# A change to a kernel

A Trainium2 kernel in raw Bass for eight cores. Each change is traced through the code before it is run; then its result is given, and at the end why.

## The inputs

From the reference program:

~~~python
D_MODEL = 1024
BATCH = 8
SEQ = 2048
DEPTH = 1
ATTN_HEADS = 8
QK_NOPE_DIM = 64
QK_ROPE_DIM = 32
QK_HEAD_DIM = QK_NOPE_DIM + QK_ROPE_DIM
V_HEAD_DIM = 64
Q_LORA_RANK = D_MODEL // 4
KV_LORA_RANK = D_MODEL // 8
ROPE_THETA = 10000.0
Q_BLOCK = 128
ATTN_WIDTH = ATTN_HEADS * V_HEAD_DIM
SSM_HEADS = 8
SSM_HEAD_DIM = 64
SSM_INNER = SSM_HEADS * SSM_HEAD_DIM
SSM_GROUPS = 2
SSM_STATE = 128
SSM_CONV = 5
SSM_CHUNK = 128
SSM_CONV_CH = SSM_INNER + 2 * SSM_GROUPS * SSM_STATE
D_MIX = ATTN_WIDTH + SSM_INNER
D_FF = 4 * D_MODEL
EPS = 1e-6
IN_SPLITS = (Q_LORA_RANK, KV_LORA_RANK, QK_ROPE_DIM, SSM_INNER, SSM_CONV_CH, 2 * SSM_HEADS)
IN_WIDTH = Q_LORA_RANK + KV_LORA_RANK + QK_ROPE_DIM + SSM_INNER + SSM_CONV_CH + 2 * SSM_HEADS
def setup_inputs(seed: int = 0) -> dict:
    key = jax.random.key(seed)
    ks = jax.random.split(key, 24)
    f32 = jnp.float32
    def nrm(k, shape, fan_in):
        return jax.random.normal(k, shape, f32) * (fan_in ** -0.5)
    def gain(k, shape):
        return 1.0 + 0.02 * jax.random.normal(k, shape, f32)
    x = jax.random.normal(ks[0], (BATCH, SEQ, D_MODEL), f32)
    positions = (jnp.arange(SEQ, dtype=jnp.int32)[None, :]
                 + jax.random.randint(ks[1], (BATCH, 1), 0, 4096, dtype=jnp.int32))
    a_log_fwd = jnp.log(jax.random.uniform(ks[13], (DEPTH, SSM_HEADS), f32, 1.0, 16.0))
    a_log_bwd = jnp.log(jax.random.uniform(ks[14], (DEPTH, SSM_HEADS), f32, 1.0, 16.0))
    def dt_bias(k):
        dt = jnp.exp(jax.random.uniform(k, (DEPTH, SSM_HEADS), f32, np.log(1e-3), np.log(1e-1)))
        return dt + jnp.log(-jnp.expm1(-dt))
    return {
        'x': x,
        'positions': positions,
        'ln_mix_g': gain(ks[2], (DEPTH, D_MODEL)),
        'w_in': nrm(ks[3], (DEPTH, D_MODEL, IN_WIDTH), D_MODEL),
        'q_a_norm_g': gain(ks[4], (DEPTH, Q_LORA_RANK)),
        'w_uq': nrm(ks[5], (DEPTH, Q_LORA_RANK, ATTN_HEADS * QK_HEAD_DIM), Q_LORA_RANK),
        'kv_a_norm_g': gain(ks[6], (DEPTH, KV_LORA_RANK)),
        'w_ukv': nrm(ks[7], (DEPTH, KV_LORA_RANK, ATTN_HEADS * (QK_NOPE_DIM + V_HEAD_DIM)), KV_LORA_RANK),
        'q_norm_g': gain(ks[8], (DEPTH, QK_HEAD_DIM)),
        'k_norm_g': gain(ks[9], (DEPTH, QK_HEAD_DIM)),
        'attn_out_norm_g': gain(ks[10], (DEPTH, ATTN_WIDTH)),
        'conv_w': nrm(ks[11], (DEPTH, SSM_CONV, 1, SSM_CONV_CH), SSM_CONV),
        'conv_b': 0.02 * jax.random.normal(ks[12], (DEPTH, SSM_CONV_CH), f32),
        'a_log_fwd': a_log_fwd,
        'a_log_bwd': a_log_bwd,
        'dt_bias_fwd': dt_bias(ks[15]),
        'dt_bias_bwd': dt_bias(ks[16]),
        'd_skip': gain(ks[17], (DEPTH, SSM_HEADS)),
        'ssm_norm_g': gain(ks[18], (DEPTH, SSM_INNER)),
        'w_out': nrm(ks[19], (DEPTH, D_MIX, D_MODEL), D_MIX),
        'ln_mlp_g': gain(ks[20], (DEPTH, D_MODEL)),
        'w_mlp_up': nrm(ks[21], (DEPTH, D_MODEL, D_FF), D_MODEL),
        'w_mlp_down': nrm(ks[22], (DEPTH, D_FF, D_MODEL), D_FF),
    }
~~~

## The kernel

This version passes the check below. Parts that the changes do not touch are left out, as marked.

~~~python
import math
from contextlib import ExitStack
import numpy as np
import concourse.bass as bass
import concourse.mybir as mybir
from concourse.bass_utils import run_bass_kernel_spmd
F32 = mybir.dt.float32
BF16 = mybir.dt.bfloat16
I32 = mybir.dt.int32
AF = mybir.ActivationFunctionType
ALU = mybir.AluOpType
AX = mybir.AxisListType
S = 2048
D = 1024
NT = 16
EPS = 1e-6
IN_W = 1968
C_LNMIX, C_LNMLP, C_QA, C_KVA, C_GK, C_GQ, C_GATT, C_GSSM, C_CONVB, C_CONVW, NCOL = 0, 8, 16, 18, 19, 20, 21, 29, 33, 41, 81
B_DTB, B_ALOG, B_DSKIP, B_GQR, B_GKR, B_INVF, NBC = 0, 16, 32, 40, 72, 104, 120
NEG = -30000.0
MAGIC = 12582912.0
TWO_PI = 2.0 * math.pi
C1 = 6.28125
C2 = TWO_PI - C1
def build_nc():
    nc = bass.Bass("TRN2", target_bir_lowering=False)
    x_d = nc.dram_tensor("x", [S, D], F32, kind="ExternalInput").ap()
    pos_d = nc.dram_tensor("pos", [128, NT], I32, kind="ExternalInput").ap()
    pcol_d = nc.dram_tensor("pcol", [128, NCOL], F32, kind="ExternalInput").ap()
    pbc_d = nc.dram_tensor("pbc", [128, NBC], F32, kind="ExternalInput").ap()
    cb_d = nc.dram_tensor("cb", [2, D], F32, kind="ExternalInput").ap()
    w_in_d = nc.dram_tensor("w_in", [D, IN_W], F32, kind="ExternalInput").ap()
    w_uq_d = nc.dram_tensor("w_uq", [256, 768], F32, kind="ExternalInput").ap()
    w_ukv_d = nc.dram_tensor("w_ukv", [128, 1024], F32, kind="ExternalInput").ap()
    w_out_d = nc.dram_tensor("w_out", [D, D], F32, kind="ExternalInput").ap()
    w_up_d = nc.dram_tensor("w_up", [D, 4096], F32, kind="ExternalInput").ap()
    w_dn_d = nc.dram_tensor("w_dn", [4096, D], F32, kind="ExternalInput").ap()
    out_d = nc.dram_tensor("out", [S, D], F32, kind="ExternalOutput").ap()
    T, A, V, G, Y = nc.tensor, nc.scalar, nc.vector, nc.gpsimd, nc.sync
    with ExitStack() as es:
        sem = lambda name: es.enter_context(nc.semaphore(name))
        sb = lambda name, shape, dt=F32: es.enter_context(nc.sbuf_tensor("s_" + name, shape, dt))
        s_a, s_v, s_g = sem("a_own"), sem("v_own"), sem("g_own")
        own = {"a": 0, "v": 0, "g": 0}
        def a_then(ins):
            own["a"] += 1
            ins.then_inc(s_a, 1)
            A.wait_ge(s_a, own["a"])
        def v_then(ins):
            own["v"] += 1
            ins.then_inc(s_v, 1)
            V.wait_ge(s_v, own["v"])
        def g_then(ins):
            own["g"] += 1
            ins.then_inc(s_g, 1)
            G.wait_ge(s_g, own["g"])
        def bc(ap, n, axis, shape):
            return ap.unsqueeze(axis).to_broadcast(shape)
# ... lines 59 to 61 left out
        ident_b = sb("ident_b", [128, 128], BF16)
# ... lines 63 to 65 left out
        QT = sb("QT", [128, 4, 8, 512], BF16)
        hT = sb("hT", [128, 8, S], BF16)
        BIG = sb("BIG", [128, 2, NT, 512])
        BIGb = BIG[:].bitcast(BF16)
        KT = BIGb[0:96, 1].rearrange("p a b -> p (a b)").rearrange("p (h s) -> p h s", s=S)
# ... lines 71 to 73 left out
        Y.dma_start(out=pcol[:], in_=pcol_d).then_inc(d_par, 16)
        Y.dma_start(out=pbc[:], in_=pbc_d).then_inc(d_par, 16)
        Y.dma_start(out=posi[:], in_=pos_d).then_inc(d_par, 16)
        PAR = 48
        g_then(G.memset(ident_f, 1.0))
        g_then(G.affine_select(out=ident_f, in_=ident_f, pattern=[[1, 128]], compare_op=ALU.is_equal,
                               fill=0.0, base=0, channel_multiplier=-1))
# ... lines 81 to 84 left out
        CONST = 4
        def tk(t):
            return slice(t * 128, (t + 1) * 128)
        def xs(c):
            return BIGb[:, 0, c, 0:512]
        def bct(i, c):
            return BIGb[:, 0, c, 512 + i * 128:512 + (i + 1) * 128]
        def zact(c):
            return BIGb[:, 1, c, 0:512]
        def prevb(c):
            return BIGb[:, 1, c, 512:1024]
        def b_tm(g, c):
            return QT[:, 2 + c // 8, 4 + c % 8 // 2, c % 2 * 256 + g * 128:c % 2 * 256 + (g + 1) * 128]
# ... lines 98 to 100 left out
        with ExitStack() as ph:
            sbp = lambda name, shape, dt=F32: ph.enter_context(nc.sbuf_tensor("s_" + name, shape, dt, side="right"))
            Vt = sbp("Vt", [128, NT, 8, 65], BF16)
            wB = sbp("wB", [128, 8, 1040], BF16)
            with ExitStack() as ph2:
                sb2 = lambda name, shape, dt=F32: ph2.enter_context(nc.sbuf_tensor("s_" + name, shape, dt))
                ps2 = lambda name, shape, dt=F32: ph2.enter_context(nc.psum_tensor("p_" + name, shape, dt))
# ... lines 108 to 153 left out
                def sp1():
                    for t in range(NT):
                        if t >= 3:
                            Y.wait_ge(g_xn, t - 2)
                        Y.dma_start(out=xt[t % 3][:], in_=x_d[tk(t), :]).then_inc(d_x[t % 3], 16)
                def pool_set():
                    for dc in range(8):
                        G.dma_start(out=wA[:, dc, :], in_=w_in_d[dc * 128:(dc + 1) * 128, 0:416]).then_inc(d_wA, 16)
                    G.dma_start(out=wuq[:], in_=w_uq_d.rearrange("(c p) n -> p c n", p=128)).then_inc(d_wq, 16)
                    G.dma_start(out=wukv[:], in_=w_ukv_d).then_inc(d_wq, 16)
# ... lines 164 to 176 left out
                def dve_wq():
                    V.wait_ge(d_wq, 32)
                    V.tensor_tensor(wuq[:], wuq[:], bc(pcol[:, C_QA:C_QA + 2], 768, 2, [128, 2, 768]), ALU.mult).then_inc(v_wq, 1)
                    V.tensor_scalar(wukv[:], wukv[:], pcol[:, C_KVA:C_KVA + 1], None, ALU.mult).then_inc(v_wq, 1)
# ... lines 181 to 362 left out
                def pool1():
# ... lines 364 to 373 left out
                    for step in range(NT + 7):
# ... lines 375 to 414 left out
                        if 0 <= t < NT:
                            S_ = st[:, t, :]
# ... lines 417 to 431 left out
            sbS = lambda name, shape, dt=F32: phS.enter_context(nc.sbuf_tensor("s_" + name, shape, dt))
# ... lines 433 to 436 left out
            PREP = sbS("PREP", [128, 4, 256])
            TAB = sbS("TAB", [128, 3232])
# ... lines 439 to 454 left out
            with ExitStack() as ph3:
                sb3 = lambda name, shape, dt=F32: ph3.enter_context(nc.sbuf_tensor("s_" + name, shape, dt, side="right"))
                ps3 = lambda name, shape, dt=F32: ph3.enter_context(nc.psum_tensor("p_" + name, shape, dt))
                NPL, NPT = 3, 6
# ... lines 459 to 463 left out
                PT = [sb3(f"PT{i}", [128, 512], BF16) for i in range(NPT)]
# ... lines 465 to 480 left out
                N_IT = 4 * 8 * NT
                STEPS = N_IT + 32
                CC = (4, 5, 6, 7, 0, 1, 2, 3)
                OFF = 16
                PACE = [("D", t, 0, 0) for t in range(NT)]
# ... lines 486 to 489 left out
                def conv_ps(i, j):
                    return psX if i == 7 and j % 2 == 1 else psC
                PR = 484
                def beside(step):
                    return PACE[step - OFF] if 0 <= step - OFF < len(PACE) else ("", 0, 0, 0)
                def at(step, first, every, n):
                    k, r = divmod(step - first, every)
                    return k if r == 0 and 0 <= k < n else None
                def split(i):
                    return i // 128, i // 16 % 8, i % 16
# ... lines 500 to 623 left out
                def dve_conv():
                    V.tensor_scalar(cw2[:].rearrange("p k c -> p (k c)"), pcol[:, C_CONVW:C_CONVW + 40], 0.5, None, ALU.mult).then_inc(v_brow, 1)
                    V.wait_ge(d_cb, 16)
                    v_then(V.tensor_scalar(brow[:], cbr, 0.5, None, ALU.mult))
                    V.wait_ge(g_m2, 1)
                    v_then(V.tensor_scalar(cbh, brow[:], m2[:, 0:1], None, ALU.mult))
                    V.scalar_tensor_tensor(brow[:], cbr, 0.5, cbh, ALU.mult, ALU.subtract).then_inc(v_brow, 1)
                def sp2():
                    Y.wait_ge(v_QT, NT)
                    Y.wait_ge(a_KT, NT)
                    Y.dma_start(out=cbr, in_=cb_d).then_inc(d_cb, 16)
# ... lines 635 to 734 left out
                def pool2():
# ... lines 736 to 754 left out
                    g_then(G.tensor_tensor(ident3[:], ident_b[:, 0:32], ident_b[:, 32:64], ALU.add))
                    G.tensor_tensor(ident3[:], ident3[:], ident_b[:, 64:96], ALU.add).then_inc(g_set, 1)
                    for qc in range(4):
                        G.wait_ge(v_ssa, qc + 1)
# ... lines 759 to 774 left out
        wo = phO.enter_context(nc.sbuf_tensor("s_wo", [128, 8, D], BF16, side="right"))
        t1 = sbS("t1", [128, 2, 512])
        ss6 = sbS("ss6", [128, NT])
        rl = [t1[:].rearrange("p a b -> p (a b)").bitcast(BF16)[:, 512 * i:512 * (i + 1)] for i in range(2)]
        NFG = 8
        U_N = 12
        d_wo, v_wo = sem("d_wo"), sem("v_wo")
        d_wup, d_wdn = [sem("d_wup0"), sem("d_wup1")], [sem("d_wdn0"), sem("d_wdn1")]
        a_hT6, p_u, a_rl, g_act, p_dn, v_acc, d_out = sem("a_hT6"), sem("p_u"), sem("a_rl"), sem("g_act"), sem("p_dn"), sem("v_acc"), sem("d_out")
        with ExitStack() as ps_all:
            psn = lambda name, shape, dt=F32: ps_all.enter_context(nc.psum_tensor("p_" + name, shape, dt))
            ps_z = [psn(f"ps_z{i}", [128, 512]) for i in range(2)]
            ps_y = psn("ps_y", [128, 512])
            ps_yo = psn("ps_yo", [128, 512])
            ps_st = psn("ps_st", [128, 512])
# ... lines 790 to 793 left out
            def wup0(dc):
                return QT[:, dc // 4, 4 + dc % 4, :]
            def wdn0(fc, half):
                return QT[:, 2 + fc // 2, 4 + fc % 2 * 2 + half, :]
            def actT(fc, tb):
                return QT[:, tb, fc, :]
            def load_wup0(fg):
                for a in range(2):
                    G.dma_start(out=QT[:, a, 4:8, :], in_=w_up_d[a * 512:(a + 1) * 512, fg * 512:(fg + 1) * 512].rearrange("(c p) f -> p c f", p=128)).then_inc(d_wup[0], 16)
            def load_wdn0(fg):
                for a in range(2):
                    G.dma_start(out=QT[:, 2 + a, 4:8, :].rearrange("p (c h) n -> p c (h n)", h=2),
                                in_=w_dn_d[fg * 512 + a * 256:fg * 512 + (a + 1) * 256, :].rearrange("(c p) n -> p c n", p=128)).then_inc(d_wdn[0], 16)
            def gains_up(fg):
                sl = fg % 2
                V.wait_ge(d_wup[sl], (32, 16)[sl] * (fg // 2 + 1))
                for dc in range(8):
                    w = wup0(dc) if sl == 0 else wup1[:, dc, :]
                    V.tensor_scalar(w, w, pcol[:, C_LNMLP + dc:C_LNMLP + dc + 1], None, ALU.mult).then_inc(v_gup, 1)
            def relu(iu):
                A.wait_ge(p_u, iu + 1)
                if iu >= 2:
                    A.wait_ge(g_act, iu - 1)
                A.activation(rl[iu % 2], psU[iu % 4][:], AF.Relu).then_inc(a_rl, 1)
            def square(iu):
                G.wait_ge(a_rl, iu + 1)
                if iu >= 16:
                    G.wait_ge(p_dn, 32 * (iu // 16 - 1) + 8 * (iu // 4 % 4 + 1))
                G.tensor_tensor(actT(iu % 4, iu // 4 % 4), rl[iu % 2], rl[iu % 2], ALU.mult).then_inc(g_act, 1)
            with ExitStack() as ph5:
                sb5 = lambda name, shape, dt=F32: ph5.enter_context(nc.sbuf_tensor("s_" + name, shape, dt))
# ... lines 825 to 838 left out
                xn6 = [TABb[:, 2080 + 1024 * i:3104 + 1024 * i] for i in range(2)]
                h8 = lambda ap: ap.rearrange("p (h d) -> p h d", d=64)
                p_t4, a_tr, p_z, a_z, p_cb, a_cb = sem("p_t4"), sem("a_tr"), sem("p_z"), sem("a_z"), sem("p_cb"), sem("a_cb")
                g_xw, p_st, v_sm, v_st, a_pv = sem("g_xw"), sem("p_st"), sem("v_sm"), sem("v_st"), sem("a_pv")
                p_zz, a_e = [sem("p_zzf"), sem("p_zzb")], [sem("a_ef"), sem("a_eb")]
                v_M, g_xd, p_y, p_yo, v_t1, g_ts, v_u = [sem("v_M0"), sem("v_M1")], sem("g_xd"), sem("p_y"), sem("p_yo"), sem("v_t1"), sem("g_ts"), sem("v_u")
                g_yg, a_sq5, g_r5, a_yn, p_tr, a_mx = sem("g_yg"), sem("a_sq5"), sem("g_r5"), sem("a_yn"), sem("p_tr"), sem("a_mx")
                d_x6, p_o, v_xa = [sem("d_x6_0"), sem("d_x6_1")], [sem("p_o0"), sem("p_o1")], [sem("v_xa0"), sem("v_xa1")]
                a_xs, g_xn6, p_t6, v_e6, v_r6, v_gup = sem("a_xs"), sem("g_xn6"), sem("p_t6"), sem("v_e6"), sem("v_r6"), sem("v_gup")
                NB = NT - 1
                def pool_xw(n):
                    d_, c = (1, NT - 1 - n) if n < NB else (0, n - NB)
                    if n >= 2:
                        G.wait_ge(p_st, n - 1)
                    G.tensor_tensor(h8(xsw[n % 2][:]), h8(xs(c)), bc(wsb[:, d_, c, :], 64, 2, [128, 8, 64]), ALU.mult).then_inc(g_xw, 1)
                def pe_st(n):
                    c = NT - 1 - n if n < NB else n - NB
                    ps = ps_yo if n < NB and n % 2 == 1 else ps_st
                    T.wait_ge(g_xw, n + 1)
                    if n < NB and n >= 2:
                        T.wait_ge(v_st, n - 1)
                    if n >= NB:
                        T.wait_ge(v_st, n)
                    for g in range(2):
                        ins = T.matmul(ps[:, g * 256:(g + 1) * 256], lhsT=b_tm(g, c), rhs=xsw[n % 2][:, g * 256:(g + 1) * 256], start=True, stop=True)
                    ins.then_inc(p_st, 1)
                def dve_sm(n):
                    d_, c = (1, NT - 1 - n) if n < NB else (0, n - NB)
                    if n == 0 or n == NB:
                        return
                    V.wait_ge(v_st, n)
                    if n >= 2:
                        V.wait_ge(a_pv, n - 1)
                    V.tensor_tensor(h8(state[n % 2][:]), h8(state[(n - 1) % 2][:]), bc(cdec[:, d_, c, :], 64, 2, [128, 8, 64]), ALU.mult).then_inc(v_sm, 1)
                def dve_sa(n):
                    ps = ps_yo if n < NB and n % 2 == 1 else ps_st
                    V.wait_ge(p_st, n + 1)
                    if n == 0 or n == NB:
                        if n > 0:
                            V.wait_ge(a_pv, n - 1)
                        V.tensor_copy(state[n % 2][:], ps[:]).then_inc(v_st, 1)
                    else:
                        V.wait_ge(v_sm, n if n < NB else n - 1)
                        V.tensor_tensor(state[n % 2][:], state[n % 2][:], ps[:], ALU.add).then_inc(v_st, 1)
                def act_pv(n):
                    A.wait_ge(v_st, n + 1)
                    if n < NB:
                        A.copy(prevb(NT - 2 - n), state[n % 2][:]).then_inc(a_pv, 1)
                    else:
                        c = n - NB
                        if c >= 2:
                            A.wait_ge(p_yo, 2 * c)
                        A.copy(prevf[c % 2], state[n % 2][:]).then_inc(a_pv, 1)
                def pe_t4(n):
                    half, g = 1 - n // 2, n % 2
                    if n >= 2:
                        T.wait_ge(a_tr, n - 1)
                    for k in range(8):
                        ins = T.transpose(ps_z[n % 2][:].bitcast(BF16)[:, tk(k)], bct(g, 8 * half + k), ident_b[:])
                    ins.then_inc(p_t4, 1)
                def act_t4(n):
                    half, g = 1 - n // 2, n % 2
                    A.wait_ge(p_t4, n + 1)
                    A.copy(QT[:, 2 + half, 4:8, :].rearrange("p j (e k) -> p (j e) k", k=256)[:, :, g * 128:(g + 1) * 128],
                           ps_z[n % 2][:].bitcast(BF16).rearrange("p (t k) -> p t k", k=128)).then_inc(a_tr, 1)
                def pe_z(t):
                    if t >= 2:
                        T.wait_ge(a_z, t - 1)
                    for dc in range(8):
                        ins = T.matmul(ps_o6[t % 2][:], lhsT=hT[:, dc, tk(t)], rhs=QT[:, dc // 4, 4 + dc % 4, :], start=dc == 0, stop=dc == 7)
                    ins.then_inc(p_z, 1)
                def act_z(t):
                    A.wait_ge(p_z, t + 1)
                    A.activation(zact(t), ps_o6[t % 2][:], AF.Silu).then_inc(a_z, 1)
                def pe_cb(n):
                    q, g = divmod(n, 2)
                    T.wait_ge(a_tr, 4) if n < 2 else T.wait_ge(a_cb, n - 1)
                    for k in range(4):
                        ins = T.matmul(ps_z[g][:, tk(k)], lhsT=bct(g, 4 * q + k), rhs=bct(2 + g, 4 * q + k), start=True, stop=True)
                    ins.then_inc(p_cb, 1)
                def act_cb(n):
                    q, g = divmod(n, 2)
                    A.wait_ge(p_cb, n + 1)
                    A.wait_ge(p_z, 4 * q + 4)
                    A.copy(hT[:, g, q * 512:(q + 1) * 512], ps_z[g][:]).then_inc(a_cb, 1)
                ZST = 6
                def sp5():
                    Y.wait_ge(v_mixE, 8)
                    for t in range(NT):
                        if t >= 2:
                            Y.wait_ge(v_xa[0], t - 1)
                            Y.wait_ge(v_xa[1], t - 1)
                        Y.dma_start(out=xt6[t % 2][:], in_=x_d[tk(t), :]).then_inc(d_x6[t % 2], 16)
                def pe4():
                    T.wait_ge(a_E, N_IT)
                    T.wait_ge(v_si, 32)
                    T.wait_ge(g_wz, 8)
                    pe_t4(0)
                    pe_t4(1)
# ... lines 938 to 953 left out
                    def Z(d_, g, c):
                        if not 0 <= c < NT:
                            return
                        if c == 0 and g == 0:
                            T.wait_ge(a_cb, 8)
                            T.wait_ge(g_set, 5)
                        else:
                            T.wait_ge(a_e[d_], 2 * c + g)
                        zz, b, r = ps_z[d_], d_ * 4 + c // 4, c % 4 * 8 + g * 4
                        z3 = zz[:].rearrange("p (h l) -> p h l", l=128)
                        T.matmul(z3, lhsT=ident_b[:], rhs=bc(nmask[:, d_, :], 4, 1, [128, 4, 128]), start=True, stop=False, skip_group_check=True)
                        T.matmul(z3, lhsT=neguT3[:, b, :], rhs=bc(ident3[0:96, r:r + 4], 128, 2, [96, 4, 128]), start=False, stop=False, skip_group_check=True)
                        for hl in range(4):
                            ins = T.matmul(zz[:, tk(hl)], lhsT=ident3[0:96, r + hl:r + hl + 1].to_broadcast([96, 128]), rhs=acsT3[:, b, :],
                                           start=False, stop=hl == 3, skip_group_check=True)
                        ins.then_inc(p_zz[d_], 1)
                    def O(half, t):
                        if not 0 <= t < NT:
                            return
                        T.wait_ge(a_mx, t + 1)
                        if t == 0:
                            T.wait_ge(a_z, NT)
                            T.wait_ge(v_wo, 4)
                            T.wait_ge(v_mixE, 8)
                        else:
                            T.wait_ge(v_xa[half], t)
                        cs = slice(half * 512, (half + 1) * 512)
                        for j in range(4):
                            T.matmul(ps_o6[half][:], lhsT=QT[:, t // 4, j, tk(t % 4)], rhs=wo[:, j, cs], start=j == 0, stop=False)
                        for j in range(4):
                            ins = T.matmul(ps_o6[half][:], lhsT=mixs[t % 4][:, j, :], rhs=wo[:, 4 + j, cs], start=False, stop=j == 3)
                        ins.then_inc(p_o[half], 1)
                    def TR(c):
                        if not 0 <= c < NT:
                            return
                        T.wait_ge(a_yn, c + 1)
                        if c > 0:
                            T.wait_ge(a_mx, c)
                        if c > 2:
                            T.wait_ge(a_hT6, c - 2)
                        for j in range(4):
                            ins = T.transpose(ps_tr[:, tk(j)], ynb[c % 2][:, tk(j)], ident_b[:])
                        ins.then_inc(p_tr, 1)
                    def T6(t):
                        if not 0 <= t < NT:
                            return
                        T.wait_ge(g_xn6, t + 1)
                        T.wait_ge(a_mx, min(t + 3, NT))
                        if t > 0:
                            T.wait_ge(a_hT6, t)
                        for dc in range(8):
                            ins = T.transpose(ps_tr[:, tk(dc)], xn6[t % 2][:, tk(dc)], ident_b[:])
                        ins.then_inc(p_t6, 1)
                    def YO(g, c):
                        if not 0 <= c < NT:
                            return
                        if c == 0 and g == 0:
                            T.wait_ge(v_st, NB)
                            T.wait_ge(a_pv, NB)
                        if 2 * c + g > 0:
                            T.wait_ge(v_t1, 2 * c + g)
                        if c > 0:
                            T.wait_ge(a_pv, NB + c)
                        for d_ in range(2):
                            if (c, d_) in ((0, 0), (NT - 1, 1)):
                                continue
                            prev = prevf[(c - 1) % 2] if d_ == 0 else prevb(c)
                            ins = T.matmul(ps_yo[:, d_ * 256:(d_ + 1) * 256], lhsT=bct(2 + g, c), rhs=prev[:, g * 256:(g + 1) * 256], start=True, stop=True)
                        ins.then_inc(p_yo, 1)
                    def Y_(g, c):
                        if not 0 <= c < NT:
                            return
                        T.wait_ge(v_M[g], c + 1)
                        T.wait_ge(g_xd, c + 1)
                        if g == 0 and c > 0:
                            T.wait_ge(v_u, c)
                        T.matmul(ps_y[:, g * 256:(g + 1) * 256], lhsT=ident_b[:], rhs=xsd[c % 2][:, g * 256:(g + 1) * 256], start=True, stop=False, skip_group_check=True)
                        for hl in range(4):
                            h = g * 4 + hl
                            for d_ in range(2):
                                ins = T.matmul(ps_y[:, h * 64:(h + 1) * 64], lhsT=Mt[g][:, d_ * 4 + hl, :], rhs=xs(c)[:, h * 64:(h + 1) * 64], start=False,
                                               stop=hl == 3 and d_ == 1, skip_group_check=True)
                        ins.then_inc(p_y, 1)
                    def U(iu):
                        tb, fc = divmod(iu, 4)
                        if iu == 0:
                            T.wait_ge(a_e[0], 2 * NT)
                            T.wait_ge(v_gup, 8)
                        if iu == 1:
                            T.wait_ge(a_e[1], 2 * NT)
                        if iu == 2:
                            T.wait_ge(v_t1, 2 * NT)
                        if iu == 3:
                            T.wait_ge(v_u, NT)
                        if iu >= 4:
                            T.wait_ge(a_rl, iu - 3)
                        T.wait_ge(a_hT6, 4 * tb + 4)
                        for dc in range(8):
                            ins = T.matmul(psU[iu % 4][:], lhsT=wup0(dc)[:, tk(fc)], rhs=hT[:, dc, tb * 512:(tb + 1) * 512], start=dc == 0, stop=dc == 7)
                        ins.then_inc(p_u, 1)
                    for s in range(NT + 7):
                        Z(0, 0, s)
                        Z(1, 0, s)
                        O(0, s - 4)
                        YO(0, s - 1)
                        Z(0, 1, s)
                        Y_(0, s - 1)
                        TR(s - 3)
                        if 0 <= s - 1 < NB:
                            pe_st(NB + s - 1)
                        YO(1, s - 1)
                        Z(1, 1, s)
                        O(1, s - 4)
                        T6(s - 5)
                        Y_(1, s - 1)
                        if 0 <= s - NT - 1 < U_N // 2:
                            U(2 * (s - NT - 1))
                            U(2 * (s - NT - 1) + 1)
                    for iu in range(U_N, 16):
                        U(iu)
                def act4():
# ... lines 1075 to 1089 left out
                    def E(d_, g, c):
                        if not 0 <= c < NT:
                            return
                        A.wait_ge(p_zz[d_], 2 * c + g + 1)
                        if c > 0:
                            A.wait_ge(v_M[g], c)
                        A.activation(Et[g][:, d_ * 4:d_ * 4 + 4, :].rearrange("p h l -> p (h l)"), ps_z[d_][:], AF.Exp).then_inc(a_e[d_], 1)
                    def SQ(c):
                        if not 0 <= c < NT:
                            return
                        A.wait_ge(g_yg, c + 1)
                        if c >= 2:
                            A.wait_ge(p_tr, c - 1)
                        for g in range(2):
                            cs = slice(g * 256, (g + 1) * 256)
                            ins = A.activation(ynb[c % 2][:, cs], yg[c % 2][:, cs], AF.Square, scale=1.0 / 16, accum_out=ss5[:, c, g:g + 1])
                        ins.then_inc(a_sq5, 1)
                    def YN(c):
                        if not 0 <= c < NT:
                            return
                        A.wait_ge(g_r5, c + 1)
                        for g in range(2):
                            cs = slice(g * 256, (g + 1) * 256)
                            ins = A.mul(ynb[c % 2][:, cs], yg[c % 2][:, cs], ss5[:, c, 2 + g:3 + g])
                        ins.then_inc(a_yn, 1)
                    def MX(c):
                        if not 0 <= c < NT:
                            return
                        A.wait_ge(p_tr, c + 1)
                        if c >= 4:
                            A.wait_ge(p_o[0], c - 3)
                            A.wait_ge(p_o[1], c - 3)
                        A.copy(mixs[c % 4][:].rearrange("p j k -> p (j k)"), ps_tr[:, 0:512]).then_inc(a_mx, 1)
                    def XS(t):
                        if not 0 <= t < NT:
                            return
                        A.wait_ge(v_xa[0], t + 1)
                        A.wait_ge(v_xa[1], t + 1)
                        if t == 0:
                            A.wait_ge(p_yo, 2 * NT)
                        else:
                            A.wait_ge(a_xs, t)
                        A.activation(sq6, BIG[:, :, t, :], AF.Square, scale=D ** -0.5, accum_out=ss6[:, t:t + 1]).then_inc(a_xs, 1)
                    def HE(t):
                        if not 0 <= t < NT:
                            return
                        A.wait_ge(p_t6, t + 1)
                        A.copy(hT[:, :, tk(t)], ps_tr[:].rearrange("p (c k) -> p c k", k=128)).then_inc(a_hT6, 1)
                    for s in range(NT + 7):
                        E(0, 0, s)
                        if 0 <= s - 2 < NB:
                            act_pv(NB + s - 2)
                        E(1, 0, s)
                        YN(s - 3)
                        E(0, 1, s)
                        MX(s - 3)
                        E(1, 1, s)
                        SQ(s - 2)
                        HE(s - 5)
                        if s == NT + 1:
                            A.wait_ge(g_ts, NT)
                        if 0 <= s - NT - 1 < U_N // 2:
                            relu(2 * (s - NT - 1))
                            XS(3 * (s - NT - 1))
                            XS(3 * (s - NT - 1) + 1)
# ... lines 1155 to 1158 left out
                def dve4():
# ... lines 1160 to 1168 left out
                    def M(g, c):
                        if not 0 <= c < NT:
                            return
                        V.wait_ge(a_e[0], 2 * c + g + 1)
                        V.wait_ge(a_e[1], 2 * c + g + 1)
                        if c > 0:
                            V.wait_ge(p_y, 2 * c - 1 + g)
                        V.tensor_tensor(Mt[g][:], Et[g][:], bc(hT[:, g, tk(c)], 8, 1, [128, 8, 128]), ALU.mult).then_inc(v_M[g], 1)
                    def T1(g, c):
                        if not 0 <= c < NT:
                            return
                        V.wait_ge(p_yo, 2 * c + g + 1)
                        if g == 0 and c > 0:
                            V.wait_ge(g_ts, c)
                        lo, hi = (1, 2) if c == 0 else (0, 1) if c == NT - 1 else (0, 2)
                        V.tensor_tensor(t1[:, lo:hi, g * 256:(g + 1) * 256].rearrange("p d (h k) -> p d h k", k=64),
                                        ps_yo[:].rearrange("p (d h k) -> p d h k", d=2, k=64)[:, lo:hi],
                                        bc(eacs[:, lo:hi, c, g * 4:g * 4 + 4], 64, 3, [128, hi - lo, 4, 64]), ALU.mult).then_inc(v_t1, 1)
                    def U(c):
                        if not 0 <= c < NT:
                            return
                        V.wait_ge(g_ts, c + 1)
                        V.wait_ge(p_y, 2 * c + 2)
                        if c >= 2:
                            V.wait_ge(a_yn, c - 1)
                        V.tensor_tensor(yg[c % 2][:], t1s[:], ps_y[:], ALU.add).then_inc(v_u, 1)
                    def XA(half, t):
                        if not 0 <= t < NT:
                            return
                        cs = slice(half * 512, (half + 1) * 512)
                        V.wait_ge(d_x6[t % 2], 16 * (t // 2 + 1))
                        V.wait_ge(p_o[half], t + 1)
                        V.tensor_tensor(BIG[:, half, t, :], xt6[t % 2][:, cs], ps_o6[half][:], ALU.add).then_inc(v_xa[half], 1)
                    for s in range(NT + 7):
# ... lines 1203 to 1213 left out
                        if s == 4:
                            gains_up(0)
                    V.wait_ge(a_xs, NT)
                    V.tensor_scalar(ss6[:], ss6[:], EPS, None, ALU.add).then_inc(v_e6, 1)
                    V.wait_ge(v_e6, 1)
                    V.reciprocal(ss6[:], ss6[:]).then_inc(v_r6, 1)
                def pool4():
                    G.wait_ge(v_mixE, 8)
# ... lines 1222 to 1228 left out
                    def YG(c):
                        if not 0 <= c < NT:
                            return
                        G.wait_ge(v_u, c + 1)
                        if c == 0:
                            G.wait_ge(a_z, NT)
                        G.tensor_tensor(yg[c % 2][:], yg[c % 2][:], zact(c), ALU.mult).then_inc(g_yg, 1)
                    def R5(c):
                        if not 0 <= c < NT:
                            return
                        G.wait_ge(a_sq5, c + 1)
                        g_then(G.tensor_scalar(ss5[:, c, 2:4], ss5[:, c, 0:2], EPS, None, ALU.add))
                        G.tensor_tensor(ss5[:, c, 2:4], ss5[:, c, 2:4], mhalf[:, 0:2], ALU.pow).then_inc(g_r5, 1)
                    def PX(t):
                        if not 0 <= t < NT:
                            return
                        G.wait_ge(v_xa[0], t + 1)
                        G.wait_ge(v_xa[1], t + 1)
                        if t >= 2:
                            G.wait_ge(p_t6, t - 1)
                        G.tensor_copy(xn6[t % 2].rearrange("p (a b) -> p a b", b=512), BIG[:, :, t, :]).then_inc(g_xn6, 1)
                    def TS(c):
                        if not 0 <= c < NT:
                            return
                        G.wait_ge(v_t1, 2 * c + 2)
                        if c > 0:
                            G.wait_ge(v_u, c)
                        if c == 0:
                            G.tensor_copy(t1s[:], t1[:, 1]).then_inc(g_ts, 1)
                        elif c == NT - 1:
                            G.tensor_copy(t1s[:], t1[:, 0]).then_inc(g_ts, 1)
                        else:
                            G.tensor_tensor(t1s[:], t1[:, 0], t1[:, 1], ALU.add).then_inc(g_ts, 1)
                    def XD(c):
                        if not 0 <= c < NT:
                            return
                        if c >= 2:
                            G.wait_ge(p_y, 2 * c - 2)
                        G.tensor_tensor(h8(xsd[c % 2]), h8(xs(c)), bc(pbc[:, B_DSKIP:B_DSKIP + 8], 64, 2, [128, 8, 64]), ALU.mult).then_inc(g_xd, 1)
# ... lines 1268 to 1291 left out
            with ExitStack() as ph7:
                sb7 = lambda name, shape, dt=F32: ph7.enter_context(nc.sbuf_tensor("s_" + name, shape, dt))
                wup1 = sb7("wup1", [128, 8, 512], BF16)
                wdn1 = sb7("wdn1", [128, 4, D], BF16)
                wup = [wup0, lambda dc: wup1[:, dc, :]]
                wdn = [wdn0, lambda fc, half: wdn1[:, fc, half * 512:(half + 1) * 512]]
                def pool6():
                    G.wait_ge(a_hT6, NT)
                    for fg in range(NFG):
                        if fg + 1 < NFG:
                            sl = (fg + 1) % 2
                            if fg > 0:
                                G.wait_ge(p_u, 16 * fg)
                            if sl == 0:
                                load_wup0(fg + 1)
                            else:
                                G.dma_start(out=wup1[:], in_=w_up_d[:, (fg + 1) * 512:(fg + 2) * 512].rearrange("(c p) f -> p c f", p=128)).then_inc(d_wup[1], 16)
                            if fg > 0:
                                G.wait_ge(p_dn, 32 * fg)
                            if sl == 0:
                                load_wdn0(fg + 1)
                            else:
                                G.dma_start(out=wdn1[:], in_=w_dn_d[(fg + 1) * 512:(fg + 2) * 512, :].rearrange("(c p) n -> p c n", p=128)).then_inc(d_wdn[1], 16)
                        if fg > 0:
                            for iu in range(fg * 16, fg * 16 + 16):
                                square(iu)
                def pe6():
                    T.wait_ge(a_hT6, NT)
                    for fg in range(NFG):
                        sl = fg % 2
                        if fg > 0:
                            T.wait_ge(v_gup, 8 * (fg + 1))
                            for iu in range(fg * 16, fg * 16 + 16):
                                tb, fc = iu // 4 % 4, iu % 4
                                T.wait_ge(a_rl, iu - 3)
                                for dc in range(8):
                                    ins = T.matmul(psU[iu % 4][:], lhsT=wup[sl](dc)[:, tk(fc)], rhs=hT[:, dc, tb * 512:(tb + 1) * 512], start=dc == 0, stop=dc == 7)
                                ins.then_inc(p_u, 1)
                        T.wait_ge(d_wdn[sl], (32, 16)[sl] * (fg // 2 + 1))
                        for t in range(NT):
                            if t % 4 == 0:
                                T.wait_ge(g_act, 16 * fg + t + 4)
                            for half in range(2):
                                n = 32 * fg + 2 * t + half
                                if n == 0:
                                    T.wait_ge(v_st, 2 * NB)
                                if n == 2:
                                    T.wait_ge(v_xa[0], NT)
                                    T.wait_ge(v_xa[1], NT)
                                if n >= 4:
                                    T.wait_ge(v_acc, n - 3)
                                for fc in range(4):
                                    ins = T.matmul(psD[n % 4], lhsT=actT(fc, t // 4)[:, tk(t % 4)], rhs=wdn[sl](fc, half), start=fc == 0, stop=fc == 3)
                                ins.then_inc(p_dn, 1)
                def act6():
                    for iu in range(16, NFG * 16):
                        relu(iu)
                def dve6():
                    for n in range(NFG * 32):
                        t, half = n % 32 // 2, n % 2
                        V.wait_ge(p_dn, n + 1)
                        if n >= 32:
                            V.wait_ge(v_acc, n - 31)
                        if n == 0:
                            V.wait_ge(v_r6, 1)
                        V.scalar_tensor_tensor(BIG[:, half, t, :], psD[n % 4], ss6[:, t:t + 1], BIG[:, half, t, :], ALU.mult, ALU.add).then_inc(v_acc, 1)
                        if n % 32 == 23 and n // 32 + 1 < NFG:
                            gains_up(n // 32 + 1)
                def sp6():
                    for t in range(NT):
                        Y.wait_ge(v_acc, 32 * (NFG - 1) + 2 * (t + 1))
                        Y.dma_start(out=out_d[tk(t), :].rearrange("p (a b) -> p a b", b=512), in_=BIG[:, :, t, :]).then_inc(d_out, 16)
                    Y.wait_ge(d_out, 16 * NT)
# ... lines 1365 to 1403 left out
_NC_CACHE = {}
# ... lines 1405 to 1426 left out
~~~

## The check

Each version is built for the chip and then run in the instruction-level simulator with its race detector on. The run must end, and the outputs must be finite and agree with the reference within bounds. A version can fail by a data race, a semaphore race, a deadlock, NaN or inf, wrong values, a read of memory that it has not written, or a refusal by the build. The simulator fills memory that was never written with NaN and refuses most reads of bytes that still belong to an earlier tile.

## Change 1, to the kernel above

~~~diff
--- before.py
+++ after.py
@@ -780,7 +780,7 @@
         U_N = 12
         d_wo, v_wo = sem("d_wo"), sem("v_wo")
         d_wup, d_wdn = [sem("d_wup0"), sem("d_wup1")], [sem("d_wdn0"), sem("d_wdn1")]
-        a_hT6, p_u, a_rl, g_act, p_dn, v_acc, d_out = sem("a_hT6"), sem("p_u"), sem("a_rl"), sem("g_act"), sem("p_dn"), sem("v_acc"), sem("d_out")
+        d_hT6, p_u, a_rl, g_act, p_dn, v_acc, d_out = [sem("d_hT6_0"), sem("d_hT6_1")], sem("p_u"), sem("a_rl"), sem("g_act"), sem("p_dn"), sem("v_acc"), sem("d_out")
         with ExitStack() as ps_all:
             psn = lambda name, shape, dt=F32: ps_all.enter_context(nc.psum_tensor("p_" + name, shape, dt))
             ps_z = [psn(f"ps_z{i}", [128, 512]) for i in range(2)]
@@ -842,9 +842,9 @@
                 g_xw, p_st, v_sm, v_st, a_pv = sem("g_xw"), sem("p_st"), sem("v_sm"), sem("v_st"), sem("a_pv")
                 p_zz, a_e = [sem("p_zzf"), sem("p_zzb")], [sem("a_ef"), sem("a_eb")]
                 v_M, g_xd, p_y, p_yo, v_t1, g_ts, v_u = [sem("v_M0"), sem("v_M1")], sem("g_xd"), sem("p_y"), sem("p_yo"), sem("v_t1"), sem("g_ts"), sem("v_u")
-                g_yg, a_sq5, g_r5, a_yn, p_tr, a_mx = sem("g_yg"), sem("a_sq5"), sem("g_r5"), sem("a_yn"), sem("p_tr"), sem("a_mx")
+                g_yg, a_sq5, g_r5, a_yn, d_mix = sem("g_yg"), sem("a_sq5"), sem("g_r5"), sem("a_yn"), [sem("d_mix0"), sem("d_mix1")]
                 d_x6, p_o, v_xa = [sem("d_x6_0"), sem("d_x6_1")], [sem("p_o0"), sem("p_o1")], [sem("v_xa0"), sem("v_xa1")]
-                a_xs, g_xn6, p_t6, v_e6, v_r6, v_gup = sem("a_xs"), sem("g_xn6"), sem("p_t6"), sem("v_e6"), sem("v_r6"), sem("v_gup")
+                a_xs, g_xn6, v_e6, v_r6, v_gup = sem("a_xs"), sem("g_xn6"), sem("v_e6"), sem("v_r6"), sem("v_gup")
                 NB = NT - 1
                 def pool_xw(n):
                     d_, c = (1, NT - 1 - n) if n < NB else (0, n - NB)
@@ -924,11 +924,24 @@
                 ZST = 6
                 def sp5():
                     Y.wait_ge(v_mixE, 8)
-                    for t in range(NT):
-                        if t >= 2:
-                            Y.wait_ge(v_xa[0], t - 1)
-                            Y.wait_ge(v_xa[1], t - 1)
-                        Y.dma_start(out=xt6[t % 2][:], in_=x_d[tk(t), :]).then_inc(d_x6[t % 2], 16)
+                    for step in range(NT + 6):
+                        c = step - 3
+                        if 0 <= c < NT:
+                            Y.wait_ge(a_yn, c + 1)
+                            if c >= 4:
+                                Y.wait_ge(p_o[0], c - 3)
+                                Y.wait_ge(p_o[1], c - 3)
+                            Y.dma_start_transpose(out=mixs[c % 4][:], in_=ynb[c % 2]).then_inc(d_mix[c % 2], 16)
+                        t = step - 5
+                        if 0 <= t < NT:
+                            Y.wait_ge(g_xn6, t + 1)
+                            Y.dma_start_transpose(out=hT[:, :, tk(t)], in_=xn6[t % 2]).then_inc(d_hT6[t % 2], 16)
+                        t = step - 3
+                        if 0 <= t < NT:
+                            if t >= 2:
+                                Y.wait_ge(v_xa[0], t - 1)
+                                Y.wait_ge(v_xa[1], t - 1)
+                            Y.dma_start(out=xt6[t % 2][:], in_=x_d[tk(t), :]).then_inc(d_x6[t % 2], 16)
                 def pe4():
                     T.wait_ge(a_E, N_IT)
                     T.wait_ge(v_si, 32)
@@ -970,7 +983,7 @@
                     def O(half, t):
                         if not 0 <= t < NT:
                             return
-                        T.wait_ge(a_mx, t + 1)
+                        T.wait_ge(d_mix[t % 2], 16 * (t // 2 + 1))
                         if t == 0:
                             T.wait_ge(a_z, NT)
                             T.wait_ge(v_wo, 4)
@@ -983,27 +996,6 @@
                         for j in range(4):
                             ins = T.matmul(ps_o6[half][:], lhsT=mixs[t % 4][:, j, :], rhs=wo[:, 4 + j, cs], start=False, stop=j == 3)
                         ins.then_inc(p_o[half], 1)
-                    def TR(c):
-                        if not 0 <= c < NT:
-                            return
-                        T.wait_ge(a_yn, c + 1)
-                        if c > 0:
-                            T.wait_ge(a_mx, c)
-                        if c > 2:
-                            T.wait_ge(a_hT6, c - 2)
-                        for j in range(4):
-                            ins = T.transpose(ps_tr[:, tk(j)], ynb[c % 2][:, tk(j)], ident_b[:])
-                        ins.then_inc(p_tr, 1)
-                    def T6(t):
-                        if not 0 <= t < NT:
-                            return
-                        T.wait_ge(g_xn6, t + 1)
-                        T.wait_ge(a_mx, min(t + 3, NT))
-                        if t > 0:
-                            T.wait_ge(a_hT6, t)
-                        for dc in range(8):
-                            ins = T.transpose(ps_tr[:, tk(dc)], xn6[t % 2][:, tk(dc)], ident_b[:])
-                        ins.then_inc(p_t6, 1)
                     def YO(g, c):
                         if not 0 <= c < NT:
                             return
@@ -1047,7 +1039,8 @@
                             T.wait_ge(v_u, NT)
                         if iu >= 4:
                             T.wait_ge(a_rl, iu - 3)
-                        T.wait_ge(a_hT6, 4 * tb + 4)
+                        T.wait_ge(d_hT6[0], 32 * tb + 32)
+                        T.wait_ge(d_hT6[1], 32 * tb + 32)
                         for dc in range(8):
                             ins = T.matmul(psU[iu % 4][:], lhsT=wup0(dc)[:, tk(fc)], rhs=hT[:, dc, tb * 512:(tb + 1) * 512], start=dc == 0, stop=dc == 7)
                         ins.then_inc(p_u, 1)
@@ -1058,13 +1051,11 @@
                         YO(0, s - 1)
                         Z(0, 1, s)
                         Y_(0, s - 1)
-                        TR(s - 3)
                         if 0 <= s - 1 < NB:
                             pe_st(NB + s - 1)
                         YO(1, s - 1)
                         Z(1, 1, s)
                         O(1, s - 4)
-                        T6(s - 5)
                         Y_(1, s - 1)
                         if 0 <= s - NT - 1 < U_N // 2:
                             U(2 * (s - NT - 1))
@@ -1099,7 +1090,7 @@
                             return
                         A.wait_ge(g_yg, c + 1)
                         if c >= 2:
-                            A.wait_ge(p_tr, c - 1)
+                            A.wait_ge(d_mix[c % 2], 16 * (c // 2))
                         for g in range(2):
                             cs = slice(g * 256, (g + 1) * 256)
                             ins = A.activation(ynb[c % 2][:, cs], yg[c % 2][:, cs], AF.Square, scale=1.0 / 16, accum_out=ss5[:, c, g:g + 1])
@@ -1112,14 +1103,6 @@
                             cs = slice(g * 256, (g + 1) * 256)
                             ins = A.mul(ynb[c % 2][:, cs], yg[c % 2][:, cs], ss5[:, c, 2 + g:3 + g])
                         ins.then_inc(a_yn, 1)
-                    def MX(c):
-                        if not 0 <= c < NT:
-                            return
-                        A.wait_ge(p_tr, c + 1)
-                        if c >= 4:
-                            A.wait_ge(p_o[0], c - 3)
-                            A.wait_ge(p_o[1], c - 3)
-                        A.copy(mixs[c % 4][:].rearrange("p j k -> p (j k)"), ps_tr[:, 0:512]).then_inc(a_mx, 1)
                     def XS(t):
                         if not 0 <= t < NT:
                             return
@@ -1130,11 +1113,6 @@
                         else:
                             A.wait_ge(a_xs, t)
                         A.activation(sq6, BIG[:, :, t, :], AF.Square, scale=D ** -0.5, accum_out=ss6[:, t:t + 1]).then_inc(a_xs, 1)
-                    def HE(t):
-                        if not 0 <= t < NT:
-                            return
-                        A.wait_ge(p_t6, t + 1)
-                        A.copy(hT[:, :, tk(t)], ps_tr[:].rearrange("p (c k) -> p c k", k=128)).then_inc(a_hT6, 1)
                     for s in range(NT + 7):
                         E(0, 0, s)
                         if 0 <= s - 2 < NB:
@@ -1142,10 +1120,8 @@
                         E(1, 0, s)
                         YN(s - 3)
                         E(0, 1, s)
-                        MX(s - 3)
                         E(1, 1, s)
                         SQ(s - 2)
-                        HE(s - 5)
                         if s == NT + 1:
                             A.wait_ge(g_ts, NT)
                         if 0 <= s - NT - 1 < U_N // 2:
@@ -1245,7 +1221,7 @@
                         G.wait_ge(v_xa[0], t + 1)
                         G.wait_ge(v_xa[1], t + 1)
                         if t >= 2:
-                            G.wait_ge(p_t6, t - 1)
+                            G.wait_ge(d_hT6[t % 2], 16 * (t // 2))
                         G.tensor_copy(xn6[t % 2].rearrange("p (a b) -> p a b", b=512), BIG[:, :, t, :]).then_inc(g_xn6, 1)
                     def TS(c):
                         if not 0 <= c < NT:
@@ -1296,7 +1272,8 @@
                 wup = [wup0, lambda dc: wup1[:, dc, :]]
                 wdn = [wdn0, lambda fc, half: wdn1[:, fc, half * 512:(half + 1) * 512]]
                 def pool6():
-                    G.wait_ge(a_hT6, NT)
+                    G.wait_ge(d_hT6[0], 8 * NT)
+                    G.wait_ge(d_hT6[1], 8 * NT)
                     for fg in range(NFG):
                         if fg + 1 < NFG:
                             sl = (fg + 1) % 2
@@ -1316,7 +1293,8 @@
                             for iu in range(fg * 16, fg * 16 + 16):
                                 square(iu)
                 def pe6():
-                    T.wait_ge(a_hT6, NT)
+                    T.wait_ge(d_hT6[0], 8 * NT)
+                    T.wait_ge(d_hT6[1], 8 * NT)
                     for fg in range(NFG):
                         sl = fg % 2
                         if fg > 0:
~~~

### Trace

1. Hunks in diff order.
   - Semaphores: `a_hT6` becomes the pair `d_hT6`. `p_tr, a_mx` become the pair `d_mix`. `p_t6` goes.
   - `sp5`: 22 steps, each with a DMA transpose of `ynb` into `mixs`, one of `xn6` into `hT`, then the `xt6` load.
   - `O` waits on `d_mix`. `TR` and `T6` are removed, so `ps_tr` loses these writers.
   - `U` waits on both `d_hT6`.
   - ACT: `SQ` waits on `d_mix`; `MX` and `HE` are removed.
   - `PX`, `pool6` and `pe6` wait on `d_hT6`.
   - Names: four single semaphores leave and four arrive.

2. Trips of `sp5`. Steps run 0..21. `c = step - 3` covers 0..15 at steps 3..18, `t = step - 5` covers 0..15 at steps 5..20, and the load uses `step - 3`. All 16 of each are issued; step 21 is empty.

3. Are the counts right?
   - `O(half,t)` waits for `16 * (t // 2 + 1)` on `d_mix[t % 2]`: t=0 gives 16, t=7 gives 64 on semaphore 1 (transposes 1,3,5,7), t=15 gives 128.
   - `SQ(c)` waits for `16 * (c // 2)`: c=2 gives 16 (transpose 0), c=15 gives 112 (1..13, seven of them). That is the last reader of the slot.
   - `U` with tb=0 waits for 32 on each, tiles 0,2 and 1,3; tb=3 waits for 128.
   - `8 * NT` = 128 is eight tiles per parity.
   The numbers agree.

4. Can two transposes in flight share a semaphore and meet a wait early? The DMA page of the Trainium skill warns that partial completions of a later DMA can fill the count of an earlier one.
   - For `d_mix`: transpose c+2 waits `a_yn` c+3, hence YN(c+2), which follows SQ(c+2) on the same ACT queue. SQ(c+2) waited for transpose c on that semaphore, so one is in flight per semaphore.
   - For `d_hT6`: transpose t+2 waits `g_xn6` t+3. PX(t+2) waited `d_hT6[t % 2]` for `16 * ((t+2) // 2)`, which includes transpose t. Again one at a time.
   - `d_x6`: load t waits both `v_xa` at t-1, so XA(t-2) has seen load t-2.
   No mixture is possible.

5. Is `mixs[c % 4]` overwritten early? At c=4 the wait is `p_o[0]` and `p_o[1]` at 1, so both halves of O(0) have finished reading slot 0. At c=15 it is 12, O(11), slot 3. These are the waits that MX had. The read of `mixs` in O follows the full DMA count.

6. `ynb`: the DMA reads after `a_yn` c+1, which YN increments on its second half. ACT is strict FIFO by the PSUM page, so the first half is finished too. The next writer, SQ(c+2), waits for the DMA's full count. `xn6`: written by PX before `g_xn6`, read by the DMA, rewritten by PX(t+2) after `d_hT6`. Both slots are guarded in both directions.

7. `hT` is the sharper question: its columns hold the scores that `act_cb` put in `hT[:, g, ...]` and `M` reads, and `pe_z` reads all eight rows. Transpose t writes `hT[:, :, tk(t)]`. Its wait is `g_xn6` t+1. Backwards: PX(t) waits `v_xa`; XA(t) waits `p_o`; O(t) waits `d_mix` for t; that DMA waited `a_yn`, reached through R5, SQ and YG from `v_u`. DVE's U(t) waits `p_y` 2t+2; both `Y_` calls wait `v_M[g]` t+1. So both M(g,t) reads are finished. For `pe_z`, O at t==0 waits `a_z` NT, after every `p_z`. Columns of other tiles are untouched. Ordered.

8. Deadlock? SP is now one queue for three streams.
   - Step s: mix(s-3), hT(s-5), load(s-3). First trips: step 3 waits YN(0), whose data need PE through `Y_(1,0)` at PE trip 1 and whose place on ACT's queue, behind `E(1,0,3)`, needs `Z(1,0,3)` at PE trip 3, still before O(0,0) at trip 4; load 0 follows. XA(0) needs mix(0) and load 0, both out.
   - Step 5: mix(2), then hT(0), which needs PX(0) from XA(0), then load 2, which needs XA(0).
   - Middle, step 10: mix(7) waits O(3); hT(5) needs O(5), mix(5) at step 8 and load 5 at step 8; load 7 needs XA(5).
   - PX(t) waits hT(t-2), SP step t+3, behind mix(t) in the same step, hence behind R5(t) on Pool. The old PX waited T6(t-2) at PE trip t+3, after TR(t), which also needed YN(t). The dependency on R5(t) is therefore old; Pool's loop order is left out.
   - SQ(c) at ACT trip c+2 waits mix(c-2) at SP step c+1, behind load(c-3) and hT(c-5), which need O(c-5) at PE trip c-1. Earlier, so no loop.
   - Tail: hT(15) at step 20 needs O(15) at PE trip 19. PE's U(6) at trip 20 needs tiles to 7, U(12) after the loop tiles to 15. No ring closes.

9. PSUM. `ps_tr` has no writers in these loops now. `psD[n % 4]` at n==1 had `a_hT6` NT before it on PE; the slot of `ps_tr` in the left-out `psD` list cannot be seen. If it is n==1, no reader of the bank remains in the printed code of this phase. `psU` keeps its own waits on `a_e`, `v_t1`, `v_u`.

10. What did the removed waits also order? `pool6` loads `wup1` into memory that phase ph5 has left. `a_hT6` NT came from ACT, so it covered ACT's earlier work. Now 128 on both `d_hT6` covers every `v_xa`, `d_mix`, `a_yn`, and through `v_u` and `v_t1` the M, E, YO and `a_pv` work. XS calls beyond trip 20 came after HE(15) before as well, so their scratch `sq6` never rested on that wait; its place is left out. `square` overwrites `QT[:, tb, 0:4]` after `p_u`; U follows O(4tb+3) through `d_hT6`, so attention data has been read.

11. Legality. The transposes are issued from SP, a HWDGE queue, into SBUF. The DMA page asks for 2-byte elements, partitions a multiple of 16 and 32-byte alignment. `hT` is BF16, rows of 128, tile offsets of 256 bytes. `xn6` starts at 2080 × 2 = 4160 bytes, 130 × 32 within TAB. The declarations of `mixs` and `ynb` are left out, but PE transposed `ynb` against the bf16 `ident_b`. Two transposing streams would corrupt silently; both kinds here are on SP, one stream, and the Pool loads printed are plain. No remote writes are printed.

12. Layout. `mixs[p, j, k]` must be `ynb[k, 128j+p]`, and `hT[p, dc, k]` be `xn6[k, 128dc+p]`. The outputs are [128,4,128] and [128,8,128] for inputs [128,512] and [128,1024], the natural block form. The Trainium skill does not say how the builder maps a three-dimensional output, so some doubt stays here and for the bare `ynb[c % 2]`.

13. Weighing. No race, shared count or ring was found. The riskiest new access is the DMA write of `hT[:, :, tk(t)]` over scores that M reads; `Y.wait_ge(g_xn6, t + 1)` closes it by the chain of step 7. What remains is builder acceptance or block order of the transpose. The forecast is a pass.

Verdict before the run: it passes the check (chance of passing: 73 in 100).

### Result

The version passed the check. It also gave the right result on a Trainium2 chip.

## Why change 1 passed

A near version failed with a semaphore race:

~~~text
SemaphoreRace: SP (I-12545) increments semaphore 227:d_mix from 16 to 32 and is not ordered after PE (I-9839)'s wait for it >= 16, which can be met by SP (I-12542) (incremented it to 16) and also by this update: on hardware the wait may pass after either.
~~~

From that version to this one:

~~~diff
--- before.py
+++ after.py
@@ -781,5 +781,5 @@
         d_wo, v_wo = sem("d_wo"), sem("v_wo")
         d_wup, d_wdn = [sem("d_wup0"), sem("d_wup1")], [sem("d_wdn0"), sem("d_wdn1")]
-        d_hT6, p_u, a_rl, g_act, p_dn, v_acc, d_out = sem("d_hT6"), sem("p_u"), sem("a_rl"), sem("g_act"), sem("p_dn"), sem("v_acc"), sem("d_out")
+        d_hT6, p_u, a_rl, g_act, p_dn, v_acc, d_out = [sem("d_hT6_0"), sem("d_hT6_1")], sem("p_u"), sem("a_rl"), sem("g_act"), sem("p_dn"), sem("v_acc"), sem("d_out")
         with ExitStack() as ps_all:
             psn = lambda name, shape, dt=F32: ps_all.enter_context(nc.psum_tensor("p_" + name, shape, dt))
@@ -843,5 +843,5 @@
                 p_zz, a_e = [sem("p_zzf"), sem("p_zzb")], [sem("a_ef"), sem("a_eb")]
                 v_M, g_xd, p_y, p_yo, v_t1, g_ts, v_u = [sem("v_M0"), sem("v_M1")], sem("g_xd"), sem("p_y"), sem("p_yo"), sem("v_t1"), sem("g_ts"), sem("v_u")
-                g_yg, a_sq5, g_r5, a_yn, d_mix = sem("g_yg"), sem("a_sq5"), sem("g_r5"), sem("a_yn"), sem("d_mix")
+                g_yg, a_sq5, g_r5, a_yn, d_mix = sem("g_yg"), sem("a_sq5"), sem("g_r5"), sem("a_yn"), [sem("d_mix0"), sem("d_mix1")]
                 d_x6, p_o, v_xa = [sem("d_x6_0"), sem("d_x6_1")], [sem("p_o0"), sem("p_o1")], [sem("v_xa0"), sem("v_xa1")]
                 a_xs, g_xn6, v_e6, v_r6, v_gup = sem("a_xs"), sem("g_xn6"), sem("v_e6"), sem("v_r6"), sem("v_gup")
@@ -932,9 +932,9 @@
                                 Y.wait_ge(p_o[0], c - 3)
                                 Y.wait_ge(p_o[1], c - 3)
-                            Y.dma_start_transpose(out=mixs[c % 4][:], in_=ynb[c % 2]).then_inc(d_mix, 16)
+                            Y.dma_start_transpose(out=mixs[c % 4][:], in_=ynb[c % 2]).then_inc(d_mix[c % 2], 16)
                         t = step - 5
                         if 0 <= t < NT:
                             Y.wait_ge(g_xn6, t + 1)
-                            Y.dma_start_transpose(out=hT[:, :, tk(t)], in_=xn6[t % 2]).then_inc(d_hT6, 16)
+                            Y.dma_start_transpose(out=hT[:, :, tk(t)], in_=xn6[t % 2]).then_inc(d_hT6[t % 2], 16)
                         t = step - 3
                         if 0 <= t < NT:
@@ -984,5 +984,5 @@
                         if not 0 <= t < NT:
                             return
-                        T.wait_ge(d_mix, 16 * (t + 1))
+                        T.wait_ge(d_mix[t % 2], 16 * (t // 2 + 1))
                         if t == 0:
                             T.wait_ge(a_z, NT)
@@ -1040,5 +1040,6 @@
                         if iu >= 4:
                             T.wait_ge(a_rl, iu - 3)
-                        T.wait_ge(d_hT6, 64 * tb + 64)
+                        T.wait_ge(d_hT6[0], 32 * tb + 32)
+                        T.wait_ge(d_hT6[1], 32 * tb + 32)
                         for dc in range(8):
                             ins = T.matmul(psU[iu % 4][:], lhsT=wup0(dc)[:, tk(fc)], rhs=hT[:, dc, tb * 512:(tb + 1) * 512], start=dc == 0, stop=dc == 7)
@@ -1090,5 +1091,5 @@
                         A.wait_ge(g_yg, c + 1)
                         if c >= 2:
-                            A.wait_ge(d_mix, 16 * (c - 1))
+                            A.wait_ge(d_mix[c % 2], 16 * (c // 2))
                         for g in range(2):
                             cs = slice(g * 256, (g + 1) * 256)
@@ -1221,5 +1222,5 @@
                         G.wait_ge(v_xa[1], t + 1)
                         if t >= 2:
-                            G.wait_ge(d_hT6, 16 * (t - 1))
+                            G.wait_ge(d_hT6[t % 2], 16 * (t // 2))
                         G.tensor_copy(xn6[t % 2].rearrange("p (a b) -> p a b", b=512), BIG[:, :, t, :]).then_inc(g_xn6, 1)
                     def TS(c):
@@ -1272,5 +1273,6 @@
                 wdn = [wdn0, lambda fc, half: wdn1[:, fc, half * 512:(half + 1) * 512]]
                 def pool6():
-                    G.wait_ge(d_hT6, 16 * NT)
+                    G.wait_ge(d_hT6[0], 8 * NT)
+                    G.wait_ge(d_hT6[1], 8 * NT)
                     for fg in range(NFG):
                         if fg + 1 < NFG:
@@ -1292,5 +1294,6 @@
                                 square(iu)
                 def pe6():
-                    T.wait_ge(d_hT6, 16 * NT)
+                    T.wait_ge(d_hT6[0], 8 * NT)
+                    T.wait_ge(d_hT6[1], 8 * NT)
                     for fg in range(NFG):
                         sl = fg % 2
~~~

The delicate place is the completion count of the two new kinds of transpose. `O(half, t)` may read `mixs[t % 4]` only when transpose t has landed, and `ynb` has two slots, so transpose c+1 can be issued while transpose c is in flight. The DMA page states the rule: engines finish independently, so two DMAs in flight on one semaphore can meet a count early.

The near version had one `d_mix`. Its message says so: PE's wait for >= 16 can be met by I-12542 or by I-12545, which takes the count from 16 to 32. With `T.wait_ge(d_mix, 16 * (t + 1))`, PE's waits for 16 are those of `O(half, 0)`, so I-9839 is one of them; SP's increments to 16 and to 32 are transposes 0 and 1. Nothing makes transpose 1 wait for transpose 0.

Here `.then_inc(d_mix[c % 2], 16)` puts neighbours on different semaphores. The next increment of the same one is transpose c+2, which waits `a_yn` c+3, behind `SQ(c+2)`'s `A.wait_ge(d_mix[c % 2], 16 * (c // 2))` on ACT's queue. That wait needs transpose c's full 16, so one increment is open per semaphore. `d_hT6[t % 2]` has the same form through `PX`'s wait before `g_xn6`. The message names only `d_mix`; the `d_hT6` half of the fault was not run separately.

The trace in hindsight. The forecast was right. Step 4 decided it: it asked whether two transposes share a semaphore and closed it with `SQ` and `PX`. The counts of step 3 recompute: c=2 waits 16, c=15 waits 112, tile t=15 needs 128, tb=3 needs 128 on each.

Step 7's "XA(t) waits `p_o`; O(t) waits `d_mix`" chain holds against the printed lines.

Steps 8 (Pool order), 9 (`psD`, declared in left-out lines), 10 (place of `sq6`) and 11 (types of `mixs`, `ynb`) rested on left-out lines; step 12 was an open doubt about block order. The pass and the right chip result settle step 12, the builder's acceptance in step 11 and the absence of a deadlock in step 8.

To carry over. When PE transposes become DMA transposes on rotating buffers, check for each wait that a DMA on its semaphore which it does not count cannot be issued until that wait has passed or the full 16 of each DMA it counts has arrived; one semaphore per slot gives that when the slot's writer waits on it.
